# A change to a kernel

A Trainium2 kernel in Tile. Each change is traced through the code before it is run; then its result is given, and at the end why.

## The inputs

From the reference program:

~~~python
D_MODEL = 1024
BATCH = 1
SEQ = 256
DEPTH = 2
GRID_W = 64
CTX_LEN = 256
D_MIX = D_MODEL
MIX_W = D_MIX // 4
EPS = 1e-6
GLA_HEADS = 4
GLA_DK = MIX_W // GLA_HEADS // 2
GLA_DV = MIX_W // GLA_HEADS
GLA_RANK = 16
GLA_GATE_NORM = 16.0
GLA_CHUNK = 16
RET_HEADS = 4
RET_DK = MIX_W // RET_HEADS
RET_DV = MIX_W // RET_HEADS
RET_CHUNK = 64
ROPE_BASE = 10000.0
S5_GROUP_CH = 16
S5_GROUPS = MIX_W // S5_GROUP_CH
S5_STATE = 64
DN_HEADS = 4
DN_DK = MIX_W // DN_HEADS
DN_DV = MIX_W // DN_HEADS
DN_CONV = 5
DN_CHUNK = 64
N_EXPERTS = 16
N_GROUPS = 4
EXPERTS_PER_GROUP = N_EXPERTS // N_GROUPS
TOP_K = 2
D_FF_EXPERT = D_MODEL // 2
N_MOD = 6
D_IN = sum(IN_SIZES)
F32 = jnp.float32
kernel_name = 'hybrid_dit_gla_ret_s5_gdn_moe'
~~~

The reference program's inputs, by name, type and shape:

~~~text
x: float32 [1, 256, 1024]
c: float32 [1, 1024]
ctx: float32 [1, 256, 1024]
c_ctx: float32 [1024]
w_ada: float32 [2, 1024, 6144]
b_ada: float32 [2, 6144]
norm_g: float32 [2, 2, 1024]
w_in: float32 [2, 1024, 3120]
w_out: float32 [2, 1024, 1024]
gla_gk_w: float32 [2, 2, 16, 128]
gla_gk_b: float32 [2, 2, 128]
ret_decay_logit: float32 [2, 2, 4]
s5_lambda_re: float32 [2, 2, 16, 64]
s5_lambda_im: float32 [2, 2, 16, 64]
s5_log_dt: float32 [2, 2, 16]
s5_b_re: float32 [2, 16, 64, 16]
s5_b_im: float32 [2, 16, 64, 16]
s5_c_re: float32 [2, 16, 16, 64]
s5_c_im: float32 [2, 16, 16, 64]
s5_d: float32 [2, 256]
s5_glu_w: float32 [2, 256, 256]
s5_glu_b: float32 [2, 256]
dn_conv_w: float32 [2, 5, 768]
dn_a_log: float32 [2, 2, 4]
dn_dt_bias: float32 [2, 2, 4]
router_w: float32 [1024, 16]
router_b: float32 [16]
moe_w_gate: float32 [2, 16, 1024, 512]
moe_w_up: float32 [2, 16, 1024, 512]
moe_w_down: float32 [2, 16, 512, 1024]
final_norm_g: float32 [1024]
~~~

## The kernel

This version passes the check below. Parts that the changes do not touch are left out, as marked.

~~~python
import numpy as np
import concourse.bass as bass
import concourse.tile as tile
from concourse import mybir
F32 = mybir.dt.float32
F32R = mybir.dt.float32r
BF16 = mybir.dt.bfloat16
I32 = mybir.dt.int32
AF = mybir.ActivationFunctionType
ALU = mybir.AluOpType
AX = mybir.AxisListType
PSUM = bass.MemoryType.PSUM
D = 1024
T = 512
LC = 256
EPS = 1e-6
FLOOR = -43.0
def shape_consts():
    c = {}
    p = np.arange(128)
    u, r = p[:, None], p[None, :]
    c["ident"] = (u == r).astype(np.float32)
# ... lines 23 to 68 left out
class Consts:
    def __init__(self, nc, pool, src):
        blocks = shape_consts()
        n = sum(v.shape[1] for v in blocks.values())
        self.t = pool.tile([128, n], F32, name="consts")
        nc.sync.dma_start(self.t, src)
        self.at = {}
        o = 0
        for k, v in blocks.items():
            self.at[k] = (o, o + v.shape[1])
            o += v.shape[1]
    def __getitem__(self, k):
        a, b = self.at[k]
        return self.t[:, a:b]
    @staticmethod
    def array():
        return np.ascontiguousarray(np.concatenate(list(shape_consts().values()), axis=1).astype(np.float32))
class K:
    def __init__(self, tc, C, ps, u, sm, ring):
        self.tc, self.nc, self.C, self.ps, self.up, self.sm, self.rp = tc, tc.nc, C, ps, u, sm, ring
        self.eps = C["eps"]
        self.track = "a"
        self.cls, self.at = 0, {}
    def bank(self, name, track=None):
        t = track or self.track
        return self.ps.tile([128, 512], F32, name="ps_" + name, tag=t, bufs=BANKS[t])
    def u(self, name, n=1024, track=None):
        t = track or self.track
        return self.up.tile([128, 1024], F32, name=name, tag=t, bufs=TILES[t])[:, :n]
    def order(self, i):
        t = self.tc
        self.at[self.cls] = t.cur_priority
        self.cls = i
        t.cur_priority = self.at.setdefault(i, 100000 * i)
    def ring(self, name="ring", which=0):
        return self.rp.tile([128, 2048], F32, name=name, tag=f"ring{which}", bufs=RINGS[which])
    def exp_ln(self):
        self.tc.keep_in_program_order(self.nc.scalar.preload_act_table_set("natural_log_exp_and_others"))
    def s(self, name, shape, bufs=1):
        return self.sm.tile(shape, F32, name=name, tag=name, bufs=bufs)
def sigmoid(nc, t):
    nc.scalar.activation(t, t, AF.Ln, bias=1.0)
    nc.scalar.activation(t, t, AF.Exp, scale=-1.0)
def gla(k, qT, kT, v, zT, gkw, t0):
    nc, C = k.nc, k.C
    nt = 4 - t0
    q0 = t0 * 128
    NQ = nt * 128
    la = k.u("gla_la").rearrange("p (t n) -> p t n", t=4)
    for half in range(2):
        lo = k.bank("gla")
        lov = lo.rearrange("p (t n) -> p t n", t=2)
        for t in range(2):
            tt = 2 * half + t
            nc.tensor.matmul(lov[:, t], zT[:, tt * 128:(tt + 1) * 128], gkw, start=True, stop=True)
        a = k.u("gla_abs", 512)
        nc.scalar.activation(a, lo, AF.Abs)
        nc.scalar.activation(a, a, AF.Exp, scale=-1.0)
        nc.scalar.activation(a, a, AF.Ln, bias=1.0)
        nc.vector.scalar_tensor_tensor(la[:, 2 * half:2 * half + 2].rearrange("p t n -> p (t n)"), lo, 0.0, a,
                                       op0=ALU.min, op1=ALU.subtract)
    b = k.u("gla_b").rearrange("p (d n) -> p d n", d=2)
# ... lines 131 to 140 left out
    ko = k.u("gla_ko").rearrange("p (d t n) -> p d t n", d=2, t=4)
    nc.gpsimd.tensor_tensor(ko[:, 0], bt[:, 0, :, 127:128].to_broadcast([128, 4, 128]), bt[:, 0], ALU.subtract)
    nc.gpsimd.tensor_tensor(ko[:, 1], bt[:, 1, :, 0:1].to_broadcast([128, 4, 128]), bt[:, 1], ALU.subtract)
    nc.scalar.activation(ko, ko, AF.Exp)
    nc.vector.tensor_tensor(ko, ko, kT.rearrange("p (t n) -> p t n", n=128)[:, None].to_broadcast([128, 2, 4, 128]),
                            ALU.mult)
    S = [{}, {}]
    for d, order in ((0, (0, 1, 2, 3)), (1, (1, 0, 3, 2))):
        kr = k.u("gla_kr", 384)
        p = k.bank("gla")
        for i in range(3):
            nc.tensor.transpose(p[:, i * 128:(i + 1) * 128], ko[:, d, order[i]], C["ident"])
        nc.scalar.activation(kr, p[:, :384], AF.Copy)
        ss = k.u("gla_s", 768).rearrange("p (i n) -> p i n", i=3)
        prev = None
        for i in range(3):
            t = order[i]
            u = k.bank("gla")
            nc.tensor.matmul(u[:, :256], kr[:, i * 128:(i + 1) * 128], v[:, t], start=True, stop=True)
# ... lines 160 to 162 left out
            prev = ss[:, i]
            S[d][order[i + 1]] = prev
    A = []
    for i in range(2):
        a = k.u(f"gla_A{i}", 2 * NQ).rearrange("p (h t r) -> p h t r", h=2, t=nt)
        A += [a[:, 0], a[:, 1]]
    AD = k.u("gla_AD", 4 * nt * 32).rearrange("p (h t r) -> p h t r", h=4, t=nt)
    def level(lv):
# ... lines 171 to 177 left out
        mb = bq[:, 1, :, 1, 0:1].to_broadcast([128, nb, h])
        nc.gpsimd.tensor_tensor(xq[:, :, 1], bq[:, 0, :, 1], mf, ALU.subtract)
        nc.gpsimd.tensor_tensor(xk[:, :, 0], mf, bq[:, 0, :, 0], ALU.subtract)
        nc.gpsimd.tensor_tensor(xq[:, :, 0], bq[:, 1, :, 0], mb, ALU.subtract)
        nc.gpsimd.tensor_tensor(xk[:, :, 1], mb, bq[:, 1, :, 1], ALU.subtract)
        nc.scalar.activation(x, x, AF.Exp)
        nc.vector.tensor_tensor(x[:, 0], x[:, 0], qT, ALU.mult)
# ... lines 185 to 200 left out
    for lvs in ((64, 1, 32, 16), (8, 4, 2)):
        xs = [level(lv) if lv > 1 else (qT, kT[:, q0:]) for lv in lvs]
        for h0 in (0, 2):
            p = [k.bank("gla") for _ in range(2)]
            for n, lv in enumerate(lvs):
                xq, xk = xs[n]
                o = n * nt * 32
                for t in range(nt):
                    for h in (h0, h0 + 1):
                        hp = slice(32 * h, 32 * h + 32)
                        for j in range(4):
                            s0 = t * 128 + j * 32
                            r0 = t * 128 + (j ^ 1) * 32 if lv == 64 else s0
                            nc.tensor.matmul(p[h - h0][32 * j:32 * j + 32, o + t * 32:o + t * 32 + 32],
                                             xk[hp, s0:s0 + 32], xq[hp, r0:r0 + 32], start=True, stop=True)
                for h in (h0, h0 + 1):
# ... lines 217 to 221 left out
                    elif lv == 1:
                        nc.vector.tensor_tensor(AD[:, h], po, C["diag2"][:, None].to_broadcast([128, nt, 32]), ALU.mult)
                    else:
                        m = C[f"glam{lv}"].bitcast(I32)
                        nc.vector.copy_predicated(AD[:, h], m[:, None].to_broadcast([128, nt, 32]), po)
    for h in range(4):
        for j in range(4):
            jp = slice(32 * j, 32 * j + 32)
            nc.gpsimd.tensor_copy(A[h][jp, :, 32 * j:32 * j + 32], AD[jp, h])
    qi = k.u("gla_qi", 2 * NQ).rearrange("p (d n) -> p d n", d=2)
    nc.scalar.activation(qi, b[:, :, q0:], AF.Exp)
# ... lines 233 to 249 left out
def norm_gate(k, oT, gT, dst, center=False):
# ... lines 251 to 258 left out
    nc.scalar.activation(sq, oT, AF.Square)
    nc.scalar.activation(l2, gT, AF.Exp, scale=-1.0)
    nc.scalar.activation(l2, l2, AF.Ln, bias=1.0)
    for i in range(2):
        p = k.bank("norm_gate")
        nc.tensor.matmul(p[:, :n], C["ones64"], sq[:, i], start=True, stop=True)
        nc.scalar.activation(sq[:, i], p[:, :n], AF.Ln, bias=k.eps, scale=1.0 / 64)
    nc.vector.scalar_tensor_tensor(l2, sq, 0.5, l2, op0=ALU.mult, op1=ALU.add)
    nc.scalar.activation(l2, l2, AF.Exp, scale=-1.0)
    nc.gpsimd.tensor_tensor(sq, oT, gT, ALU.mult)
    nc.vector.tensor_tensor(dst, sq, l2, ALU.mult)
def ret(k, qT, kT, v, dlog, t0):
    nc, C = k.nc, k.C
    nt = 4 - t0
    NQ = nt * 128
    lg = k.s("ret_lg", [128, 12])
    a = k.s("ret_a", [128, 12])
    nc.scalar.activation(a, dlog, AF.Abs)
    nc.scalar.activation(a, a, AF.Exp, scale=-1.0)
    nc.scalar.activation(a, a, AF.Ln, bias=1.0)
    nc.vector.scalar_tensor_tensor(lg, dlog, 0.0, a, op0=ALU.min, op1=ALU.subtract)
    dmeq = k.u("ret_dm")
# ... lines 281 to 287 left out
    for d in range(2):
        for hp in range(2):
            i = 8 + 2 * d + hp
            nc.scalar.activation(eq[:, d, hp], C["row_f" if d == 0 else "row_b"], AF.Exp, scale=lg[:, i:i + 1])
    ek = k.s("ret_ek", [128, 8])
    nc.vector.tensor_tensor(ek, C["col8"], lg[:, :8], ALU.mult)
    nc.scalar.activation(ek, ek, AF.Exp)
    cd = k.s("ret_cd", [128, 4])
    nc.scalar.activation(cd, lg[:, 8:], AF.Exp, scale=128.0)
    for x, o in ((kT, 256), (qT, 256 - t0 * 128)):
        m = k.u("ret_m", 512).rearrange("p (a n) -> p a n", a=2)
# ... lines 299 to 303 left out
        nc.vector.tensor_tensor(m, pv, C["rope_s"][:, None].to_broadcast([128, 2, 256]), ALU.mult)
        nc.gpsimd.tensor_tensor(xs, xs, C["rope_c"][:, None].to_broadcast([128, 2, 256]), ALU.mult)
        nc.vector.tensor_tensor(xs, xs, m, ALU.add)
    kr = k.u("ret_kr").rearrange("p (t n) -> p t n", t=4)
# ... lines 308 to 315 left out
    S = [{}, {}]
    for d, order in ((0, (0, 1, 2, 3)), (1, (1, 0, 3, 2))):
        vs = k.u("ret_vs").rearrange("p (t h n) -> p t h n", t=4, h=4)
        nc.gpsimd.tensor_tensor(vs, v.rearrange("p t (h n) -> p t h n", h=4),
                                ek[:, None, 4 * d:4 * d + 4, None].to_broadcast([128, 4, 4, 64]), ALU.mult)
        ss = k.u("ret_s", 768).rearrange("p (i a n) -> p i a n", i=3, a=2)
        prev = None
        for i in range(3):
            t = order[i]
            u = k.bank("ret")
            for hp in range(2):
# ... lines 327 to 335 left out
            prev = s
            S[d][order[i + 1]] = s
    A = []
    for i in range(2):
# ... lines 340 to 358 left out
    for d in range(2):
        nc.gpsimd.tensor_tensor(qi[:, d], qT.rearrange("p a (t n) -> p a t n", n=128),
                                eq[:, d, :, None].to_broadcast([128, 2, nt, 128]), ALU.mult)
    oT = k.u("ret_o", 2 * NQ).rearrange("p (a n) -> p a n", a=2)
# ... lines 363 to 376 left out
def tri_inverse(nc, N, G, X, P):
    def view(t, row, col, n, nr, ncol, step):
        return bass.AP(tensor=t.tensor, offset=t.offset + col * 32 + row,
                       ap=[list(t.ap[0]), [step, n], [32, ncol], [1, nr]])
    nc.vector.tensor_scalar(view(G, 1, 0, 16, 1, 1, 66), view(N, 1, 0, 16, 1, 1, 66), -1.0, None, op0=ALU.mult)
    for b in (2, 4, 8):
        nb = 16 // b
        step = 2 * b * 33
        C, A = view(N, b, 0, nb, b, b, step), view(G, 0, 0, nb, b, b, step)
        B, O = view(G, b, b, nb, b, b, step), view(G, b, 0, nb, b, b, step)
# ... lines 387 to 396 left out
    def dot(eng, out, left, right, nr, ncol, nk, scratch):
        pv = scratch[:, :ncol * nr * nk].rearrange("p (c r k) -> p c r k", c=ncol, r=nr)
        eng.tensor_tensor(pv, left.rearrange("p k r -> p r k")[:, None].to_broadcast([128, ncol, nr, nk]),
                          right[:, :, None].to_broadcast([128, ncol, nr, nk]), ALU.mult)
        if eng is nc.vector:
            eng.tensor_reduce(out, pv, op=ALU.add, axis=AX.X)
        else:
            while nk > 2:
                nk //= 2
                eng.tensor_tensor(pv[:, :, :, :nk], pv[:, :, :, :nk], pv[:, :, :, nk:2 * nk], ALU.add)
            eng.tensor_tensor(out, pv[:, :, :, 0], pv[:, :, :, 1], ALU.add)
    for i, (eng, c0, c1) in enumerate(((nc.vector, 0, 4), (nc.gpsimd, 12, 16), (nc.vector, 4, 8), (nc.vector, 8, 12))):
        xv = X[:, c0 * 16:c1 * 16].rearrange("p (c r) -> p c r", r=16)
        k0 = 8 if c0 >= 8 else 0
        dot(eng, xv, Nn[:, k0:], view(G, k0, c0, 1, 16 - k0, c1 - c0, 1)[:, 0], 16, c1 - c0, 16 - k0, P[i])
        for r0, r1, nk in ((0, 8, 8), (8, 16, 16)):
            dot(eng, view(G, 16 + r0, c0, 1, r1 - r0, c1 - c0, 1)[:, 0],
                view(G, 16 + r0, 16, 1, r1 - r0, nk, 1)[:, 0], xv[:, :, :nk], r1 - r0, c1 - c0, nk, P[i])
def dn(k, dram, xs, cw, gab, prm, t0):
    nc, C = k.nc, k.C
    nt = 4 - t0
    NQ = nt * 128
    g0 = t0 // 2
    ys = {}
    for n in (1, 2, 0):
        x = xs[n]
        s0 = g0 if n == 0 else 0
        o = s0 * 256
        y = k.u("dn_y")
# ... lines 426 to 428 left out
        for i in range(2):
# ... lines 430 to 432 left out
            for j in (0, 1, 3, 4):
                lo, hi = max(0, 2 - j), 256 - max(0, j - 2)
                nc.vector.scalar_tensor_tensor(yi[:, :, lo:hi], xi[:, :, lo + j - 2:hi + j - 2], cw[:, b, j:j + 1],
                                               yi[:, :, lo:hi], op0=ALU.mult, op1=ALU.add)
        e = k.u("dn_e").rearrange("p (a n) -> p a n", a=2)
        yy, ee = ys[n][:, :, o:], e[:, :, o:]
        nc.vector.tensor_scalar(yy, yy, FLOOR, None, op0=ALU.max)
        nc.scalar.activation(ee, yy, AF.Exp, scale=-1.0)
        sigmoid(nc, ee)
        nc.gpsimd.tensor_tensor(yy, yy, ee, ALU.mult)
        if n < 2:
            nc.scalar.activation(ee, yy, AF.Square)
            for i in range(2):
                p = k.bank("dn")
                nc.tensor.matmul(p[:, :512 - o], C["ones64"], ee[:, i], start=True, stop=True)
                nc.scalar.activation(ee[:, i], p[:, :512 - o], AF.Ln, bias=k.eps)
            nc.scalar.activation(ee, ee, AF.Exp, scale=-0.5)
            if n == 0:
                nc.vector.scalar_tensor_tensor(yy, yy, 0.125, ee, op0=ALU.mult, op1=ALU.mult)
            else:
                nc.vector.tensor_tensor(yy, yy, ee, ALU.mult)
    yq, yk, yv = ys[0], ys[1], ys[2]
# ... lines 455 to 471 left out
    nc.scalar.activation(t1, ab, AF.Abs)
    nc.scalar.activation(t1, t1, AF.Exp, scale=-1.0)
    nc.scalar.activation(t1, t1, AF.Ln, bias=1.0)
    nc.vector.scalar_tensor_tensor(ab, ab, 0.0, t1, op0=ALU.max, op1=ALU.add)
    al = k.s("dn_al", [128, 8])
# ... lines 477 to 491 left out
    be = k.s("dn_be", [128, 4, 8])
# ... lines 493 to 497 left out
    for d in range(2):
        fb = "fb"[d]
        w = ww[:, 1024 * d:1024 * d + 1024].rearrange("p (a q r) -> p a q r", a=2, q=16)
        for i, cn in ((0, "dn_b" + fb), (1, "dn_bi")):
            nc.gpsimd.tensor_tensor(w[:, i].rearrange("p (t h) r -> p t h r", t=4),
                                    C[cn][:, None, None].to_broadcast([128, 4, 4, 32]),
                                    la[:, :, 8 * i + 4 * d:8 * i + 4 * d + 4, None].to_broadcast([128, 4, 4, 32]),
# ... lines 505 to 541 left out
    yield
    k.track = "a"
    N, G = k.u("dn_N"), k.u("dn_G")
    nc.sync.dma_start(N, dram[0])
    nc.gpsimd.memset(G, 0.0)
    nc.gpsimd.memset(G[:, ::33], 1.0)
    X = k.u("dn_X", 512)
    P = [p[:, i:i + 1024] for p in (k.ring("dn_P", 1), k.ring("dn_P", 1)) for i in (0, 1024)]
# ... lines 550 to 553 left out
    for d in range(2):
        t = k.ring("dn_bd", 1)
        (nc.gpsimd if d else nc.vector).memset(t, 0.0)
        bd.append([t[:, h * 1024:h * 1024 + 1024].rearrange("p (q n) -> p q n", q=8) for h in range(2)])
    for j in range(4):
# ... lines 559 to 570 left out
    for d in range(2):
        f = slice(4 * d, 4 * d + 4)
        VB = vr if d else k.u("dn_VB").rearrange("p (t h n) -> p t h n", t=4, h=4)
        KO.append(kr if d else KO0)
        for out, src, fac, eng in ((KE, kr, eg[:, 0], nc.vector), (VB, vr, be, nc.gpsimd), (KO[d], kr, eg[:, 1], nc.gpsimd)):
            eng.tensor_tensor(out, src, fac[:, :, f, None].to_broadcast([128, 4, 4, 64]), ALU.mult)
        wt.append(k.u("dn_wt").rearrange("p (a n) -> p a n", a=2))
        for hp in range(2):
            p = k.bank("dn")
            for t in range(4):
                for h in range(2):
                    hh = 2 * hp + h
                    nc.tensor.matmul(p[64 * h:64 * h + 64, t * 128:(t + 1) * 128], KE[:, t, hh],
                                     bd[d][t // 2][:, 4 * (t % 2) + hh], start=True, stop=True)
            nc.scalar.activation(wt[d][:, hp], p, AF.Copy, scale=-1.0)
        u0.append(k.u("dn_u0").rearrange("p (t h n) -> p t h n", t=4, h=4))
        for half in range(2):
# ... lines 588 to 594 left out
    for j in range(4):
        jp = slice(32 * j, 32 * j + 32)
        for d in range(2):
            for h in range(nt // 2):
                nc.gpsimd.tensor_copy(bd[d][h][jp, :, 32 * j:32 * j + 32],
                                      qc[jp, d, 2 * h:2 * h + 2].rearrange("p t h r -> p (t h) r"))
    qi = []
# ... lines 602 to 622 left out
    oo = [k.bank("dn_oo") for _ in range(2)]
    order = [[4 * t + j for t in (0, 1, 2, 3) for j in range(4)],
             [4 * t + j for t in (1, 0, 3, 2) for j in (3, 2, 1, 0)]]
    sb = k.u("dn_s").rearrange("p (d i a n) -> p d i a n", d=2, i=2, a=2)
    sbd = [[sb[:, d, i] for i in range(2)] for d in range(2)]
    nc.gpsimd.memset(sb, 0.0)
    sd = [k.s(f"dn_sd{d}", [128, 2, 64]) for d in range(2)]
    begun = set()
    for n in range(16):
        for d in range(2):
            c = order[d][n]
            t, j = divmod(c, 4)
            jp = slice(32 * j, 32 * j + 32)
            S = sbd[d][n % 2]
# ... lines 637 to 650 left out
        for d in range(2):
            c = order[d][n]
            t, j = divmod(c, 4)
            jp = slice(32 * j, 32 * j + 32)
# ... lines 655 to 661 left out
            for h in range(2):
                hs, hc = slice(64 * h, 64 * h + 64), slice(64 * h, 64 * h + 64)
                if n:
                    nc.gpsimd.tensor_tensor(sd[d][hs], S[hs, :, hc], el[hs, d, :, c, None].to_broadcast([64, 2, 64]),
                                            ALU.mult)
                    nc.vector.tensor_tensor(S1[hs, :, hc], sd[d][hs], pv[hs], ALU.add)
                else:
                    nc.vector.tensor_copy(S1[hs, :, hc], pv[hs])
    oT = k.u("dn_o", 2 * NQ).rearrange("p (a n) -> p a n", a=2)
# ... lines 671 to 679 left out
def cmul(nc, eng, o, a, b, tmp, neg_im=False):
    eng.tensor_tensor(o[0], a[0], b[0], ALU.mult)
    eng.tensor_tensor(tmp, a[1], b[1], ALU.mult)
    eng.tensor_tensor(o[0], o[0], tmp, ALU.subtract)
    eng.tensor_tensor(o[1], a[0], b[1], ALU.mult)
    eng.tensor_tensor(tmp, a[1], b[0], ALU.mult)
    if neg_im:
        nc.vector.scalar_tensor_tensor(o[1], o[1], -1.0, tmp, op0=ALU.mult, op1=ALU.subtract)
    else:
        eng.tensor_tensor(o[1], o[1], tmp, ALU.add)
def s5_steps(k, lam):
    nc = k.nc
    v = nc.vector
    sm = k.s("s5_sm", [128, 18, 32])
    def w(i):
        return sm[:, i]
    TWO_PI = 6.283185307179586
# ... lines 697 to 708 left out
    nc.scalar.activation(su, th, AF.Sin)
    nc.scalar.activation(kk, th, AF.Sin, scale=0.5)
    k.exp_ln()
    v.tensor_tensor(er, lam[:, 0], dt, ALU.mult)
# ... lines 713 to 743 left out
def s5(k, dram, dramk, st, get, bc, dskip, gw, gb, dst, t0):
    nc, C = k.nc, k.C
    v, e = nc.vector, nc.gpsimd
    lr, li, bsr, bsi, r8, c8, s8 = st
    c0 = 32 * (t0 // 2)
# ... lines 749 to 774 left out
    def spread(eng, name, h, src, a0, pp, neg):
        gs = slice(8 * h, 8 * h + 8)
        o = [k.u(name).rearrange("p (g t c) -> p g t c", g=8, t=8) for _ in range(2)]
        tm = k.u("s5_tm").rearrange("p (g t c) -> p g t c", g=8, t=8)
        cmul(nc, eng, o, [src[:, a0 + i, gs, None].to_broadcast([128, 8, 8, 16]) for i in range(2)],
             [pp[:, i, gs, :, None].to_broadcast([128, 8, 8, 16]) for i in range(2)], tm, neg_im=neg)
        return o
    inj = []
    for h in range(2):
        F = spread(e, "s5_F", h, bbv, 0, pin, False)
# ... lines 785 to 794 left out
    ET = []
# ... lines 796 to 798 left out
    for h in range(2):
        E = spread(v, "s5_E", h, bcv, 2, pout, True)
# ... lines 801 to 803 left out
        for s in range(2):
            for q in range(4):
# ... lines 806 to 812 left out
                for i in range(2):
                    nc.tensor.matmul(o[:, 7], bbv[:, i, g], bcv[:, 2, g] if i == 0 else ncim[:, g * 16:g * 16 + 16],
                                     start=i == 0, stop=i == 1)
        for q in range(4):
# ... lines 817 to 822 left out
        T = k.u("s5_T").rearrange("p (g n) -> p g n", g=8)
# ... lines 824 to 826 left out
    W = [k.u("s5_W").rearrange("p (g n) -> p g n", g=16) for _ in range(2)]
    R = k.u("s5_R")
# ... lines 829 to 839 left out
    yield
    k.track = "b"
    su = get()
    d0 = dram[0].rearrange("(s c) (h g n) -> h s g c n", s=8, h=2, g=8)
# ... lines 844 to 849 left out
    I = [k.u("s5_I").rearrange("p (g n) -> p g n", g=16) for _ in range(2)]
# ... lines 851 to 860 left out
    yield
    k.track = "b"
    t = [k.u("s5_t") for _ in range(2)]
    tv = [x.rearrange("p (g n) -> p g n", g=16) for x in t]
# ... lines 865 to 876 left out
    S = W
# ... lines 878 to 886 left out
    for h in range(2):
        E, T = ET[h]
# ... lines 889 to 902 left out
    v.tensor_scalar(z, z, FLOOR / g2, None, op0=ALU.max)
    nc.scalar.activation(z, z, AF.Exp, scale=-g2)
    sigmoid(nc, z)
    e.tensor_tensor(y, y, z, ALU.mult)
    yield
    k.track = "b"
    nc.sync.dma_start(dram[1][:, :16 * nch], y)
    d1 = dram[1][:, :16 * nch].rearrange("(s c) (h g n) -> h s g c n", s=8, h=2, g=8)
# ... lines 911 to 915 left out
    for o in range(2):
# ... lines 917 to 922 left out
        v.tensor_scalar(x, p[:, :n], gb[:, o:o + 1], FLOOR, op0=ALU.add, op1=ALU.max)
        nc.scalar.activation(x, x, AF.Exp, scale=-1.0)
        sigmoid(nc, x)
        v.tensor_tensor(out[:, o].rearrange("p (n s) -> p s n", s=8), yt[:, o], x.rearrange("p (s n) -> p s n", s=8),
                        ALU.mult)
    yield
SECTIONS = dict(gq=(0, 128), gk=(128, 256), gv=(256, 512), gg=(512, 768), gz=(768, 800), rq=(800, 1056), rk=(1056, 1312),
                rv=(1312, 1568), rg=(1568, 1824), su=(1824, 2080), dq=(2080, 2336), dk=(2336, 2592), dv=(2592, 2848),
                dg=(2848, 3104), ab=(3104, 3120))
LOADS = (("dk",), ("dv",), ("dq",), ("ab", "gz"), ("gv",), ("gq", "gk"), ("su",), ("rk",), ("rq",), ("rv",), ("gg",), ("dg",),
         ("rg",))
CAPS = (128, 96)
def width(load):
    return sum(SECTIONS[n][1] - SECTIONS[n][0] for n in load)
def small_params(a):
    def per_part(x):
        x = np.asarray(x)
        return np.moveaxis(x.reshape(-1, 128), 1, 0)
    def everywhere(x):
        x = np.asarray(x).reshape(1, -1)
        return np.broadcast_to(x, (128, x.size))
# ... lines 944 to 954 left out
    lam = [np.asarray(a[n]).transpose(1, 3, 0, 2) for n in ("s5_lambda_re", "s5_lambda_im")]
    lam.append(np.repeat(np.asarray(a["s5_log_dt"]).transpose(1, 0, 2)[:, None], 64, 1))
    blocks["lam"] = np.stack(lam, 2).reshape(128, 96)
    for i in range(2):
        d = np.zeros((4, 32, 4, 16), np.float32)
        dd = np.asarray(a["s5_d"])[i].reshape(4, 4, 16)
        for c in range(16):
            d[:, c, :, c] = dd[:, :, c].T
        blocks[f"skip{i}"] = d.reshape(128, 64)
        blocks[f"glu_b{i}"] = per_part(np.asarray(a["s5_glu_b"])[i])
        dl = np.asarray(a["ret_decay_logit"])[i]
        blocks[f"ret{i}"] = np.concatenate(
            [everywhere(dl), np.repeat(dl.reshape(2, 2, 2).transpose(2, 0, 1).reshape(2, 4), 64, 0)], 1)
        blocks[f"dn{i}"] = np.concatenate([everywhere(np.asarray(a["dn_dt_bias"])[i]),
                                           everywhere(np.asarray(a["dn_a_log"])[i])], 1)
        blocks[f"cw{i}"] = np.asarray(a["dn_conv_w"])[i].T.reshape(6, 128, 5).transpose(1, 0, 2).reshape(128, 30)
    blocks["router_b"] = everywhere(a["router_b"])
    blocks["router_w"] = np.asarray(a["router_w"]).reshape(8, 128, 16).transpose(1, 0, 2).reshape(128, 128)
    return blocks
def arrays(a):
    a = {n: np.asarray(x) for n, x in a.items()}
    out = {"consts": Consts.array()}
    out["params"] = np.concatenate(list(small_params(a).values()), 1)
    xx = np.concatenate([a["ctx"][0], a["x"][0]], 0)
    out["xT"] = xx.T.reshape(8, 128, 512).transpose(1, 0, 2).reshape(128, 4096)
    out["w_ada"] = a["w_ada"].reshape(2, 2, 4, 128, 12, 512).transpose(0, 4, 1, 3, 2, 5).reshape(24, 2, 128, 2048)
    w = a["w_in"].reshape(2, 8, 128, 3120)
    for j, load in enumerate(LOADS):
        cols = np.concatenate([w[..., SECTIONS[n][0]:SECTIONS[n][1]] for n in load], -1)
        out[f"w_in{j}"] = cols.transpose(0, 2, 1, 3).reshape(2, 128, -1)
    out["w_out"] = a["w_out"].reshape(2, 8, 128, 4, 256).transpose(0, 3, 2, 1, 4).reshape(8, 128, 2048)
    g = a["moe_w_gate"].reshape(32, 2, 4, 128, 512).transpose(0, 1, 3, 2, 4).reshape(32, 2, 128, 2048)
    u = a["moe_w_up"].reshape(32, 2, 4, 128, 512).transpose(0, 1, 3, 2, 4).reshape(32, 2, 128, 2048)
    d = a["moe_w_down"].reshape(32, 4, 128, 2, 512).transpose(0, 3, 2, 1, 4).reshape(32, 2, 128, 2048)
    out["w_moe"] = np.concatenate([g, u, d], 1)
    gk = np.zeros((2, 33, 256), np.float32)
    gk[:, :16, :128] = a["gla_gk_w"][:, 0]
    gk[:, 16:32, 128:] = a["gla_gk_w"][:, 1]
    gk[:, 32] = a["gla_gk_b"].reshape(2, 256)
    out["gkw"] = gk
    bc = []
    for n in ("s5_b_re", "s5_b_im"):
        bc.append(np.tile(a[n].transpose(0, 2, 1, 3).reshape(2, 64, 256), (1, 2, 1)))
    for n in ("s5_c_re", "s5_c_im"):
        bc.append(np.tile(a[n].transpose(0, 3, 1, 2).reshape(2, 64, 256), (1, 2, 1)))
    out["s5_bc"] = np.stack(bc, 2).reshape(2, 128, 1024)
    out["glu_w"] = a["s5_glu_w"].reshape(2, 2, 128, 256).transpose(0, 2, 1, 3).reshape(2, 128, 512)
    return {n: np.ascontiguousarray(x, dtype=np.float32) for n, x in out.items()}
def mods(k, P, sc, w, mod, layer, part):
    nc, C = k.nc, k.C
    p = k.bank("mods", "p")
    for r in range(2):
        for j in range(4):
            nc.tensor.matmul(p[32 * j:32 * j + 32], sc[:, 4 * r + j], w[r][:, j], start=r == 0, stop=r == 1)
    a = k.s("mods", [128, 512])
    nc.scalar.activation(a, p, AF.Copy)
    q = k.bank("mods", "p")
    for j in range(4):
        nc.tensor.matmul(q[:, 2 * j:2 * j + 2], a[:, j * 128:(j + 1) * 128], C["pick"], start=True, stop=True)
    o = 48 * layer + 4 * part
    nc.vector.tensor_tensor(mod[:, 4 * part:4 * part + 4], q[:, :8].rearrange("p (a b) -> p a b", b=2),
                            P["b_ada"][:, o:o + 4][:, :, None].to_broadcast([128, 4, 2]), ALU.add)
def rstd(k, xT, lo, hi):
    nc, C = k.nc, k.C
    n = hi - lo
    p = k.bank("rstd")
    for r in range(4):
        sq = k.u("sq", 2 * n).rearrange("p (a n) -> p a n", a=2)
        nc.scalar.activation(sq, xT.t[r].rearrange("p (a n) -> p a n", a=2)[:, :, lo:hi], AF.Square)
        for e in range(2):
            j = 2 * (r % 2) + e
            nc.tensor.matmul(p[32 * j:32 * j + 32, :n], C["ones"][:, :32], sq[:, e], start=r < 2, stop=r >= 2)
    s = k.u("rs", n)
    nc.scalar.activation(s, p[:, :n], AF.Copy)
    q = k.bank("rstd")
    nc.tensor.matmul(q[:, :n], C["ones"], s, start=True, stop=True)
    r = k.u("rstd", n)
    nc.scalar.activation(r, q[:, :n], AF.Ln, bias=k.eps, scale=1.0 / (32 * D))
    nc.scalar.activation(r, r, AF.Exp, scale=-0.5)
    return r
class Rows:
    def __init__(self, k, name, n, track="w"):
        self.n, self.per = n, 1024 // n
        self.t = [k.u(name, track=track) for _ in range(8 // self.per)]
    def __call__(self, i, a=0, b=None):
        o = (i % self.per) * self.n
        return self.t[i // self.per][:, o + a:o + (self.n if b is None else b)]
def modulate(k, xT, hT, g, mod, shift, lo):
    nc = k.nc
    A = k.s("mod_A", [128, 8, 2], bufs=2)
    nc.vector.scalar_tensor_tensor(A, mod[:, 8 * shift + 8:8 * shift + 16], 1.0, g[:, :, None].to_broadcast([128, 8, 2]),
                                   op0=ALU.add, op1=ALU.mult)
    r = rstd(k, xT, lo, T)
    for i in range(8):
        h = hT(i)
        (nc.vector if i % 2 else nc.gpsimd).tensor_tensor(h, xT(i, lo), r, ALU.mult)
        for s in range(2):
            a, b = (0, LC) if s else (LC, T)
            if a >= lo:
                nc.vector.tensor_scalar(h[:, a - lo:b - lo], h[:, a - lo:b - lo], A[:, i, s:s + 1],
                                        mod[:, 8 * shift + i, s:s + 1], op0=ALU.mult, op1=ALU.add)
def project(k, hT, w, load, t0, take, late):
    nc = k.nc
    o = 0
    for name in load:
        n = SECTIONS[name][1] - SECTIONS[name][0]
        if name in ("gv", "rv", "ab"):
            n2 = n + 32 if name == "ab" else n
            per = 2 if n2 == 256 else 4
            for t in range(0, 4, per):
                p = k.bank("project", "p")
                for tt in range(per):
                    for i in range(8):
                        nc.tensor.matmul(p[:, tt * n2:(tt + 1) * n2], hT(i, (t + tt) * 128, (t + tt + 1) * 128),
                                         w[:, i, o:o + n2], start=i == 0, stop=i == 7)
                take(name, t, p)
        elif name != "gz":
            q0 = t0 * 128 if name in ("gq", "rq", "dq", "gg", "rg", "dg") else 0
            for b in range(n // 128):
                p = k.bank("project", "p")
                for i in range(8):
                    nc.tensor.matmul(p[:, :T - q0], w[:, i, o + b * 128:o + b * 128 + 128], hT(i, q0), start=i == 0,
                                     stop=i == 7)
                take(name, b, p[:, :T - q0])
        o += n
def mixers(k, I, P, S, modulated, load_w, between, layer):
    nc, C = k.nc, k.C
    t0 = 2 * layer
    NQ = T - t0 * 128
    got, out = {}, {}
    abz = k.s("abz", [128, 4, 48])
    def take(name, b, p):
        n = p.shape[-1]
        if name in ("dk", "dv", "dq", "rk", "rq"):
            if b == 0:
                got[name] = k.u(name, 2 * n)
            nc.scalar.activation(got[name][:, b * n:(b + 1) * n], p, AF.Copy, scale=0.125 if name == "rq" else 1.0)
        elif name in ("gq", "gk"):
            if "gqk" not in got:
                got["gqk"] = k.u("gqk")
            got[name] = got["gqk"][:, 512:] if name == "gk" else got["gqk"][:, :n]
            nc.scalar.activation(got[name], p, AF.Copy, scale=32.0 ** -0.5 if name == "gq" else 1.0)
        elif name == "ab":
            nc.vector.tensor_copy(abz.rearrange("p t n -> p (t n)"), p[:, :192])
        elif name in ("gv", "rv"):
            if b == 0:
                got[name] = k.u(name)
            nc.scalar.activation(got[name][:, b * 256:b * 256 + 512], p, AF.Copy)
        elif name in ("gg", "rg", "dg"):
            if b == 0:
                got[name] = k.u("mix_" + name, 2 * n, track="w")
            nc.vector.tensor_scalar(got[name][:, b * n:(b + 1) * n], p, FLOOR, None, op0=ALU.max)
        else:
            if b == 0:
                got[name] = k.u(name)
            nc.scalar.activation(got[name][:, b * 512:(b + 1) * 512].rearrange("p (s n) -> p s n", s=8),
                                 p.rearrange("p (n s) -> p s n", s=8), AF.Copy)
    def two(name):
        return got[name].rearrange("p (a n) -> p a n", a=2)
    def four(name):
        return got[name].rearrange("p (t n) -> p t n", t=4)
    def proj(name):
        k.track = "b" if name[0] in "gs" else "a"
        j = [name in load for load in LOADS].index(True)
        project(k, hT, load_w(j), LOADS[j], t0, take, None)
        between()
    def gate(o, g, center=False):
        g = two(g)
        norm_gate(k, o, g, g, center)
        return g
    def s5_in():
        k.track = "b"
        return got["su"].rearrange("p (h s n) -> p h s n", h=2, s=8)
    def s5_out():
        out["s5"] = k.u("mix_s5", 2 * NQ, track="w").rearrange("p (a n) -> p a n", a=2)
        return out["s5"]
    k.track = "b"
    bc = k.u("s5_bc")
    nc.sync.dma_start(bc, I["s5_bc"][layer])
    def glu_w():
        gw = k.u("glu_w", 512)
        nc.sync.dma_start(gw, I["glu_w"][layer])
        return gw.rearrange("p (h n) -> p h n", h=2)
    m_s5 = s5(k, S["dram"][2:4], S["dram5"], S["s5"][layer], s5_in, bc.rearrange("p (a n) -> p a n", a=4),
              P[f"skip{layer}"].rearrange("p (s c) -> p s c", s=4), glu_w, P[f"glu_b{layer}"], s5_out, t0)
    next(m_s5)
    hT = modulated()
    for n in ("dk", "dv", "dq", "ab"):
        proj(n)
    m_dn = dn(k, S["dram"][:2], [two(n) for n in ("dq", "dk", "dv")], P[f"cw{layer}"].rearrange("p (b j) -> p b j", j=5),
              abz[:, :, :16], P[f"dn{layer}"], t0)
    k.order(1)
    next(m_dn)
    o_dn = next(m_dn)
    k.order(0)
    proj("su")
    k.order(1)
    next(m_s5)
    k.order(2)
    for n in ("gv", "gq"):
        proj(n)
    k.order(3)
    proj("dg")
    k.order(1)
    k.track = "a"
    o_dn = gate(o_dn, "dg")
    next(m_s5)
    k.track = "b"
    k.order(2)
    zg = k.u("gla_zg", 768)
    zT, gkw = zg[:33, :512], zg[:33, 512:]
    q = k.bank("zT")
    for t in range(4):
        nc.tensor.transpose(q[:32, t * 128:(t + 1) * 128], abz[:, t, 16:], C["ident"])
    nc.vector.tensor_copy(zT[:32], q[:32])
    nc.gpsimd.memset(zT[32:33], 1.0)
    nc.sync.dma_start(gkw, I["gkw"][layer])
    o_gla = gla(k, got["gq"], got["gk"], four("gv"), zT, gkw, t0)
    k.order(3)
    proj("gg")
    k.track = "b"
    k.order(2)
    o_gla = gate(o_gla, "gg")
    k.order(1)
    next(m_s5)
    k.order(3)
    for n in ("rk", "rv", "rq", "rg"):
        proj(n)
    k.order(2)
    k.track = "a"
    o_ret = ret(k, two("rq"), two("rk"), four("rv"), P[f"ret{layer}"], t0)
    o_ret = gate(o_ret, "rg", center=True)
    k.order(4)
    return [o_gla, o_ret, out["s5"], o_dn]
def out_project(k, ws, mix, xT, mod, t0):
    nc = k.nc
    q0 = t0 * 128
    for m in range(8):
        w = ws[m // 2]
        p = k.bank("out_project", "ap"[m % 2])
        o = (m % 2) * 128
        for i in range(8):
            nc.tensor.matmul(p[:, :T - q0], w[:, i, o:o + 128], mix[i // 2][:, i % 2], start=i == 0, stop=i == 7)
        for s in range(2):
            a, b = (0, LC) if s else (LC, T)
            if a >= q0:
                nc.vector.scalar_tensor_tensor(xT(m, a, b), p[:, a - q0:b - q0], mod[:, 16 + m, s:s + 1], xT(m, a, b),
                                               op0=ALU.mult, op1=ALU.add)
def route(k, h2, P, nt, cap):
    nc, C = k.nc, k.C
    v = nc.vector
    buf = k.u("rt")
    x, sel, ms, eq, oh1, oh2, rank, t = (buf[:, i * 64:i * 64 + nt * 16].rearrange("p (t e) -> p t e", t=nt)
                                         for i in range(8))
    rsel, cwo = (k.s(n, [128, 4, 16])[:, :nt] for n in ("rt_rsel", "rt_cwo"))
    p = k.bank("route")
    pv = p[:, :nt * 16].rearrange("p (t e) -> p t e", t=nt)
    rw = P["router_w"].rearrange("p (i e) -> p i e", i=8)
    for tt in range(nt):
        for i in range(8):
            nc.tensor.matmul(pv[:, tt], h2(i, tt * 128, (tt + 1) * 128), rw[:, i], start=i == 0, stop=i == 7)
    v.tensor_scalar(x, pv, FLOOR, None, op0=ALU.max)
    nc.scalar.activation(x, x, AF.Exp, scale=-1.0)
    v.tensor_scalar(x, x, 1.0, None, op0=ALU.add)
    v.reciprocal(x, x)
    v.tensor_tensor(sel, x, P["router_b"][:, None].to_broadcast([128, nt, 16]), ALU.add)
    pr = buf[:, 512:512 + nt * 24].rearrange("p (t g e) -> p t g e", t=nt, g=4)
    sv = sel.rearrange("p t (g e) -> p t g e", g=4)
    for i, (l, r) in enumerate(((sv[..., 0:2], sv[..., 2:4]), (sv[..., 0::2], sv[..., 1::2]),
                                (sv[..., 0:2], sv[..., 3:1:-1]))):
        v.tensor_tensor(pr[..., 2 * i:2 * i + 2], l, r, ALU.add)
    g = k.s("rt_g", [128, 4, 4])[:, :nt]
    m = k.s("rt_m", [128, 4])[:, :nt]
    v.tensor_reduce(g, pr, op=ALU.max, axis=AX.X)
    def first_max(o, src, w):
        n = src.shape[-1]
        mb = m[:, :, None].to_broadcast([128, nt, n])
        v.tensor_reduce(m, src, op=ALU.max, axis=AX.X)
        v.tensor_tensor(o, src, mb, ALU.is_equal)
        v.tensor_tensor(o, o, w[:, None].to_broadcast([128, nt, n]), ALU.mult)
        v.tensor_reduce(m, o, op=ALU.max, axis=AX.X)
        v.tensor_tensor(o, o, mb, ALU.is_equal)
# ... lines 1237 to 1251 left out
        nc.tensor.matmul(pv[:, tt], C["before"], t[:, tt], start=tt == 0, stop=True)
# ... lines 1253 to 1257 left out
    mxi = k.sm.tile([128, 1], I32, name="rt_mxi", tag="rt_mxi", bufs=2)
# ... lines 1259 to 1282 left out
    slot = k.sm.tile([128, 2, 4], I32, name="rt_slot", tag="rt_slot", bufs=2)
    v.tensor_copy(slot[:, :, :nt], r)
    return rsel, slot, wm, cwo, mxi
def moe(k, I, P, S, h2, xT, mod, load_e, layer):
# ... lines 1287 to 1289 left out
    q0 = T - nt * 128
    k.track = "b"
    rsel, slot, wm, cwo, mxi = route(k, h2, P, nt, cap)
    hi, lo = [], []
    for t in range(nt):
        a, b = k.u("h2_hi", track="a"), k.u("h2_lo", track="a")
        hi.append(a.bitcast(F32R))
        lo.append(b.bitcast(F32R))
        for half in range(2):
            p = k.bank("moe")
# ... lines 1300 to 1302 left out
            nc.scalar.activation(hi[t][:, c], p, AF.Copy)
            nc.vector.tensor_tensor(lo[t][:, c], p, a[:, c], ALU.subtract)
    def split(w):
        his, l = [], k.ring("w_lo", 1).bitcast(F32R)
        for i in range(2):
            c = slice(1024 * i, 1024 * i + 1024)
            h = k.u("w_hi", track="w")
            nc.scalar.activation(h.bitcast(F32R), w[:, c], AF.Copy)
            nc.vector.tensor_tensor(l[:, c], w[:, c], h, ALU.subtract)
            his += [h.bitcast(F32R)[:, :512], h.bitcast(F32R)[:, 512:]]
        return [(his[i], l[:, 512 * i:512 * i + 512]) for i in range(4)]
    def product(p, xs, ws, first, last):
        n = len(ws)
        for i, ((xh, xl), (wh, wl)) in enumerate(zip(xs, ws)):
            nc.tensor.matmul(p, xh, wh, start=first and i == 0, stop=False)
            nc.tensor.matmul(p, xh, wl, start=False, stop=False)
            nc.tensor.matmul(p, xl, wh, start=False, stop=last and i == n - 1)
    def gather(e):
# ... lines 1321 to 1324 left out
        for half in range(2):
            d = slice(512 * half, 512 * half + 512)
            p = k.bank("gather", "a")
            for t in range(nt):
                nc.tensor.matmul(p[:cap], sel[:, t], hi[t][:, d], start=t == 0, stop=False)
                nc.tensor.matmul(p[:cap], sel[:, t], lo[t][:, d], start=False, stop=t == nt - 1)
            if half:
                nc.vector.tensor_copy(xr[:cap, d], p[:cap])
            else:
                nc.scalar.activation(xr[:cap, d], p[:cap], AF.Copy)
        x = [k.u("xe").rearrange("p (i s) -> p i s", i=8)[:, :, :cap] for _ in range(2)]
# ... lines 1336 to 1345 left out
    def into(xs, e, j):
        p = k.bank("up", "p")[:cap]
        for half in range(2):
            product(p, xs[4 * half:4 * half + 4], split(load_e(e, j + half)), half == 0, half == 1)
        return p
    Y = S["Y"][layer]
    xs = gather(0)
    pg = into(xs, 0, 0)
    for e in range(16):
# ... lines 1355 to 1371 left out
        for half in range(2):
# ... lines 1373 to 1375 left out
            if half:
                nc.vector.tensor_copy(o, p[:cap])
            else:
                nc.scalar.activation(o, p[:cap], AF.Copy)
        nc.scalar.dma_start(Y[e * cap:(e + 1) * cap], y[:cap])
    acc = []
    for t in range(nt):
        ya, yb = k.u("ya"), k.u("yb")
        for i, o in ((0, ya), (1, yb)):
            nc.gpsimd.indirect_dma_start(out=o, out_offset=None, in_=Y,
                                         in_offset=bass.IndirectOffsetOnAxis(ap=slot[:, i, t:t + 1], axis=0))
        nc.scalar.activation(ya, ya, AF.Copy, scale=wm[:, 0, t:t + 1])
        nc.vector.scalar_tensor_tensor(ya, yb, wm[:, 1, t:t + 1], ya, op0=ALU.mult, op1=ALU.add)
        acc.append(ya)
    n = nc.values_load(mxi[:1], min_val=0, max_val=T)
    with k.tc.If(n > cap):
        NT = nt * 128
        hx = Rows(k, "hx", NT)
        for i in range(8):
            p = k.bank("moe")
            for t in range(nt):
                for j, src in enumerate((hi, lo)):
                    nc.tensor.matmul(p[:, t * 128:(t + 1) * 128], src[t][:, i * 128:(i + 1) * 128].bitcast(F32), C["ident"],
                                     start=j == 0, stop=j == 1)
# ... lines 1400 to 1431 left out
    for t in range(nt):
        for half in range(2):
# ... lines 1434 to 1437 left out
            for i in range(4):
                m = 4 * half + i
                x = xT(m, q0 + t * 128, q0 + t * 128 + 128)
                s = 1 if q0 + t * 128 < LC else 0
                nc.vector.scalar_tensor_tensor(x, p[:, i * 128:(i + 1) * 128], mod[:, 40 + m, s:s + 1], x, op0=ALU.mult,
                                               op1=ALU.add)
def trunk(tc, I, out):
    nc = tc.nc
    from contextlib import ExitStack
    with ExitStack() as st:
        pool = lambda n, b, **kw: st.enter_context(tc.tile_pool(name=n, bufs=b, **kw))
        pp, ring, u, sm = pool("pp", 1), pool("ring", 1), pool("u", 1), pool("sm", 1)
        ps, dr = pool("ps", 1, space=PSUM), pool("dr", 1, space=bass.MemoryType.DRAM)
# ... lines 1451 to 1453 left out
        pt = pp.tile([128, sum(shapes.values())], F32, name="params")
# ... lines 1455 to 1458 left out
        C = Consts(nc, pp, I["consts"])
        k = K(tc, C, ps, u, sm, ring)
        def load(src, n=2048, which=0):
            w = k.ring(which=which)
            nc.sync.dma_start(w[:, :n], src)
            return w
        def rows(src):
            x = Rows(k, "xT", T, "b")
            for i, t in enumerate(x.t):
                nc.sync.dma_start(t, src[:, 1024 * i:1024 * i + 1024])
            return x
        xT = rows(I["xT"])
        mod = [pp.tile([128, 48, 2], F32, name=f"mod{i}") for i in range(2)]
        S = dict(dram=[dr.tile([128, 1024], F32, name=f"scratch{i}") for i in range(4)],
                 dram5=[dr.tile([16, 8, 240], F32, name=f"scratch5{i}") for i in range(2)],
                 xT=dr.tile([128, 4096], F32, name="xT_kept"),
                 Y=[dr.tile([16 * CAPS[i], 1024], F32, name=f"Y{i}") for i in range(2)])
        S["s5"] = s5_steps(k, P["lam"].rearrange("p (a g) -> p a g", a=3))
        sc = pp.tile([128, 8, 32], F32, name="sc")
        cs, cv = k.s("cs", [128, 16]), P["c"]
        nc.vector.tensor_scalar(cs, cv, FLOOR, None, op0=ALU.max)
        nc.scalar.activation(cs, cs, AF.Exp, scale=-1.0)
        nc.vector.tensor_scalar(cs, cs, 1.0, None, op0=ALU.add)
        nc.vector.reciprocal(cs, cs)
        nc.gpsimd.memset(sc, 0.0)
        nc.vector.tensor_tensor(sc[:, :, :2], cv.rearrange("p (i s) -> p i s", s=2), cs.rearrange("p (i s) -> p i s", s=2),
                                ALU.mult)
        todo = [(i, j) for i in range(2) for j in range(12)]
        def condition():
            i, j = todo.pop(0)
            w = [load(I["w_ada"][12 * i + j, h]).rearrange("p (i n) -> p i n", i=4) for h in range(2)]
            mods(k, P, sc, w, mod[i], i, j)
        for _ in range(4):
            condition()
        for layer in range(2):
            t0 = 2 * layer
            g = P["norm_g"].rearrange("p (l n i) -> p l n i", l=2, n=2)
            def load_w(j):
                n = 8 * width(LOADS[j])
                return load(I[f"w_in{j}"][layer], n)[:, :n].rearrange("p (i n) -> p i n", i=8)
            def between():
                if todo:
                    condition()
            def modulated():
                k.track = "a"
                hT = Rows(k, "hT", T)
                modulate(k, xT, hT, g[:, layer, 0], mod[layer], 0, 0)
                return hT
            if layer:
                for i, t in enumerate(xT.t):
                    nc.sync.dma_start(S["xT"][:, 1024 * i:1024 * i + 1024], t)
            mix = mixers(k, I, P, S, modulated, load_w, between, layer)
            ws = [load(I["w_out"][4 * layer + i]).rearrange("p (i n) -> p i n", i=8) for i in range(4)]
            xT = rows(S["xT"] if layer else I["xT"])
            out_project(k, ws, mix, xT, mod[layer], t0)
            k.track = "a"
            hT = Rows(k, "h2", T - t0 * 128)
            modulate(k, xT, hT, g[:, layer, 1], mod[layer], 3, t0 * 128)
            moe(k, I, P, S, hT, xT, mod[layer], lambda e, i: load(I["w_moe"][16 * layer + e, i]), layer)
        k.track = "b"
        r = rstd(k, xT, LC, T)
        for h in range(2):
            o = k.u("out").rearrange("p (i n) -> p i n", i=4)
            for i in range(4):
                nc.vector.scalar_tensor_tensor(o[:, i], xT(4 * h + i, LC), P["final_g"][:, 4 * h + i:4 * h + i + 1], r,
                                               op0=ALU.mult, op1=ALU.mult)
            nc.sync.dma_start(out[:, h * 1024:h * 1024 + 1024].rearrange("p (i n) -> p i n", i=4), o)
TILES = dict(a=8, b=16, w=8)
BANKS = dict(a=4, b=2, p=2)
RINGS = (3, 3)
def build(nc, shapes):
    I = {n: nc.dram_tensor("in_" + n, list(s), F32, kind="ExternalInput").ap() for n, s in shapes.items()}
    out = nc.dram_tensor("out", [128, 2048], F32, kind="ExternalOutput").ap()
    with tile.TileContext(nc) as tc:
        trunk(tc, I, out)
def kernel(**inputs):
    import concourse.bacc as bacc
    from concourse.bass_utils import run_bass_kernel_spmd
    arr = arrays(inputs)
    nc = bacc.Bacc("TRN2", target_bir_lowering=False, num_devices=1)
    build(nc, {n: x.shape for n, x in arr.items()})
    r = run_bass_kernel_spmd(nc, [{"in_" + n: x for n, x in arr.items()}], core_ids=[0])
    o = r.results[0]["out"]
    return np.ascontiguousarray(o.reshape(128, 8, 256).transpose(2, 1, 0).reshape(1, 256, 1024))
~~~

## The check

Each version is built for the chip and then run in the instruction-level simulator with its race detector on. The run must end, and the outputs must be finite and agree with the reference within bounds. A version can fail by a data race, a semaphore race, a deadlock, NaN or inf, wrong values, a read of memory that it has not written, or a refusal by the build. The simulator fills memory that was never written with NaN and refuses most reads of bytes that still belong to an earlier tile. Tile gives a tile its slot at its first write; tiles of one tag take their slots in the order in which the code first writes them, while other ready work may be reordered; a deadlock over slots is found when the kernel is built. The race detector takes semaphore waits and drains, with what follows from them, as order. Queue order serves between TensorE's matmuls and transposes, except in the row-tile case below; on another engine it does not order a compute instruction's write after an earlier compute instruction's read, whatever the distance. It also counts as data races, when nothing orders them, two engines on one PSUM bank and 32-partition quadrant, reads included; two matmuls from different row tiles of one tiling mode into one bank and quadrant; and two Pool instructions in which different Q7 cores both read or both write the same 16 partitions, the cores being counted from each operand's start partition. A wait on an engine's compute instruction covers its earlier compute instructions. Most reads of SBUF or PSUM bytes last written under another tensor's name are refused, padding included.

## Change 1, to the kernel above

~~~diff
--- before.py
+++ after.py
@@ -1047,12 +1047,12 @@
     r = rstd(k, xT, lo, T)
     for i in range(8):
         h = hT(i)
-        (nc.vector if i % 2 else nc.gpsimd).tensor_tensor(h, xT(i, lo), r, ALU.mult)
+        nc.vector.tensor_tensor(h, xT(i, lo), r, ALU.mult)
         for s in range(2):
             a, b = (0, LC) if s else (LC, T)
             if a >= lo:
-                nc.vector.tensor_scalar(h[:, a - lo:b - lo], h[:, a - lo:b - lo], A[:, i, s:s + 1],
-                                        mod[:, 8 * shift + i, s:s + 1], op0=ALU.mult, op1=ALU.add)
+                nc.scalar.activation(h[:, a - lo:b - lo], h[:, a - lo:b - lo], AF.Identity, scale=A[:, i, s:s + 1],
+                                     bias=mod[:, 8 * shift + i, s:s + 1])
 def project(k, hT, w, load, t0, take, late):
     nc = k.nc
     o = 0
@@ -1137,8 +1137,11 @@
         return gw.rearrange("p (h n) -> p h n", h=2)
     m_s5 = s5(k, S["dram"][2:4], S["dram5"], S["s5"][layer], s5_in, bc.rearrange("p (a n) -> p a n", a=4),
               P[f"skip{layer}"].rearrange("p (s c) -> p s c", s=4), glu_w, P[f"glu_b{layer}"], s5_out, t0)
+    k.order(0)
+    hT = modulated()
+    k.order(1)
     next(m_s5)
-    hT = modulated()
+    k.order(0)
     for n in ("dk", "dv", "dq", "ab"):
         proj(n)
     m_dn = dn(k, S["dram"][:2], [two(n) for n in ("dq", "dk", "dv")], P[f"cw{layer}"].rearrange("p (b j) -> p b j", j=5),
~~~

### Trace

1. The diff, in order.
- `modulate`, first line: the multiply into `h` goes to VectorE for all eight `i`; even ones were on GpSimd. Buffers: `hT` (tag "w"), `xT` (tag "b"), `rstd` tile (tag "a").
- `modulate`, inner loop: the affine becomes a ScalarE `AF.Identity`, with `scale=A[:, i, s:s + 1]` and `bias=mod[:, 8 * shift + i, s:s + 1]`.
- `mixers`: `k.order(0)` and `hT = modulated()` now precede the first `next(m_s5)`, which runs under `k.order(1)`; then `k.order(0)` before the projections. No line there sets `k.track`.

2. Is the ScalarE form legal and equal? The Trainium skill states that ACTIVATE computes func(scale * in + bias), with per-partition pointer operands allowed. Both are `[128, 1]` fp32 in SBUF, and the result is h*A + mod, as before. Identity is a filler function of 1 ULP budget. For layer 0, `lo=0`: s=0 covers columns 256:512, s=1 covers 0:256. For `lo=256` only s=0 runs, columns 0:256. The ranges are unchanged.

3. Who writes `A`, `mod` and `r` first? `A` is written by `scalar_tensor_tensor` at the head of `modulate`; `mod[0]` columns 0 to 15 come from the four `condition()` calls (4 columns each); `r` comes from `rstd`. The VectorE-to-ScalarE dependency through `h` is between tracked tile accesses, and Tile emits its semaphores. No race arises here.

4. `order` by hand in layer 0: `cls` is 0, so `k.order(0)` stores and restores the same priority; then class 1 starts at 100000, and class 0 resumes. In layer 1 the class on entry is 4, and `modulated` moves to class 0. That alters priorities only; dependencies remain.

5. Which track does the first part of `s5` now use? Before, `k.track = "b"` preceded `bc`, and nothing intervened before `next(m_s5)`. Now `modulated` executes `k.track = "a"` first; `Rows(k, "hT", T)` passes "w" explicitly and `rstd` leaves the track alone. `order` does not touch it either. So `next(m_s5)` starts with "a". The printed head of `s5` sets no track; each later part does, after its `yield`. Lines 749 to 774 and several other pieces are left out, so an assignment there cannot be excluded; the printed body inherits the caller's track.

6. Count tag "a" tiles that outlive that first part, with `TILES = dict(a=8, b=16, w=8)`. `spread` returns two `k.u(name)` tiles; `E` therefore holds 2 per `h`, 4 in all. `T = k.u("s5_T")` adds 1 per `h`, 2 in all. The later `E, T = ET[h]` shows that these are read after two yields. `W` adds 2, kept by the later `S = W`. That makes 4 + 2 + 2 = 8, all slots. `R = k.u("s5_R")` is a ninth first write, behind the others in the same tag.

7. Can `R` get a slot? Transients `s5_F` and `s5_tm` free theirs, but the eight of step 6 end only with the third part's reads. If `R` is only short-lived and reaches a slot before all eight are taken, is that possible? `R` is created after both `W` and both `ET` entries; Tile gives slots at first write, in code order for writes. `W`'s first writes are in lines left out, so the exact interleaving of `W` and `R` is not visible.

8. Does the build progress even if `R` does find a slot? Next comes `proj("dk")`: `got[name] = k.u(name, 2 * n)` on "a" waits for one of the eight. Its source banks come from `k.bank("project", "p")`, with `BANKS` giving 2 to "p". First trip: banks for b=0 and b=1 fill; their ScalarE copies have no destination slot. `dv`, `dq`, `ab` and the `mods` banks queue behind in tag "p".
The last link is `proj("su")`, which also needs a "p" bank after those. The second and third `s5` parts need `su`. So the slots wait for `s5`'s third part, that for `su`, `su` for "p" banks, and those banks for the copy into `dk`, which waits for the slots. The cycle is closed.

9. Had the tiles stayed on "b": `xT` 4, `bc` 1 and nine more make 14 of 16 before transients; `modulated` ahead of them also lets `xT` be finished with earlier. Tag "w" holds four `hT` tiles in both orders. PSUM tag "a" has 4 banks, more than the 2 of "b", and `rstd`'s are freed. Nothing fails there.

10. Ranking: the arithmetic is sound, and no unordered access appears. The inherited track puts at least eight long-lived `s5` tiles into the eight-slot tag that `dk` needs first. That should be found as a slot deadlock during the build; the unseen lines 749 to 774 are the main doubt.

Verdict before the run: it deadlocks (chance of passing: 14 in 100).

### Result

The version deadlocked.

~~~text
DeadlockException: Deadlock detected!
Tile dn_al_7762 (needed by I-7763, InstActivation from kernel.py::477) is waiting for a slot of tag 'dn_al' (without tag= or offset=, a tile's tag is its name) of pool 'sm' (bufs=1); all of that tag's slots are held by dn_al_911.
Tile ret_lg_9627 (needed by I-9632, InstTensorScalarPtr from kernel.py::279) is waiting for a slot of tag 'ret_lg' (without tag= or offset=, a tile's tag is its name) of pool 'sm' (bufs=1); all of that tag's slots are held by ret_lg_3254.
Tile s5_pout_7174 (needed by I-7177, InstTensorCopy from kernel.py::766) is waiting for a slot of tag 's5_pout' (without tag= or offset=, a tile's tag is its name) of pool 'sm' (bufs=1); all of that tag's slots are held by s5_pout_323.
Tile ps_mods_646 (needed by I-647, InstMatmult from kernel.py::1008) is waiting for a slot of tag 'p' of pool 'ps' (bufs=2); all of that tag's slots are held by ps_project_621, ps_project_632.
Tile ring_686 (needed by I-687, InstDMACopy from kernel.py::1466) is waiting for a slot of tag 'ring0' of pool 'ring' (bufs=3); all of that tag's slots are held by ring_642, ring_644, ring_663.
Tile s5_E_414 (needed by I-419, InstTensorTensor from kernel.py::684) is waiting for a slot of tag 'a' of pool 'u' (bufs=8); all of that tag's slots are held by s5_E_413, s5_bb_332, s5_bz_410, s5_inj_349, s5_inj_362, s5_inj_384, s5_inj_397, s5_tm_415.
If the tiles on a line above must be live at the same time, raise bufs= for their tag or give some of them another tag.
  line 1542, in kernel: build(nc, {n: x.shape for n, x in arr.items()})
  line 1535, in build: with tile.TileContext(nc) as tc:
~~~

## Trying a fix

Step 5 found it: `modulated()` leaves `k.track` at "a" for `next(m_s5)`. The message confirms tag 'a' of pool 'u', bufs=8: s5_E_414, wanted at line 684, waits behind eight `s5` tiles, s5_E_413 to s5_tm_415. Restoring "b" after the moved call mends this.

~~~diff
--- before.py
+++ after.py
@@ -1140,4 +1140,5 @@
     k.order(0)
     hT = modulated()
+    k.track = "b"
     k.order(1)
     next(m_s5)
~~~

The first part of `s5` returns to tag "b", with 16 slots and 2 banks, the tag it had in the passing kernel, and `xT` is read earlier than before. The four `hT` tiles stay within tag "w". The other waits in the message should follow from this one. What remains is a fault hidden by the build: the ScalarE affine or the new priorities in layer 1, and a rounding change that reaches the router. Chance of passing: 86 in 100.

The patched version passed the check.

The run confirms that the tag alone stood in the way: with it restored the build ends, and the ScalarE affine and the earlier `modulated()` pass too, though the patched version was not run on a chip. The patch cures the fault and adds no order. It gives up no part of the change.

## Why change 1 failed

The rule is in the kernel's `u` and in the message: `t = track or self.track` picks the tag when the tile is made, and that tag's slots must cover all that is live together, scratch tiles included. Before the change `modulated()` ran after the first part of `s5`, so the `k.track = "b"` set ahead of `bc` still stood for that part.

On a chip. The build stops while the instructions are being ordered, so no program exists and nothing reaches a chip.

The trace in hindsight. Step 5 decided it: the inherited "a" track. The cycle drawn afterwards has other holders and another ninth tile than the reported one; its links through `su`, the "p" banks and `dk` stand.

Step 6: "That makes 4 + 2 + 2 = 8, all slots" and "`R = k.u("s5_R")` is a ninth first write". The eight holders are one `bb`, four `inj`, one `bz`, one `E` and one `tm`; the ninth is the second `E`, ahead of `T`, `W` and `R`. The lines that create the `bb`, `bz` and `inj` tiles are not printed.

Step 7: "Transients `s5_F` and `s5_tm` free theirs" holds for the earlier ones, which are not among the holders. It leaves out that the `s5_tm` of the `E` spread is live, and takes a slot, when the second `E` is first written.

Step 8 sends the cycle through "`s5`'s third part"; the blocked write is already inside the first part's `cmul`, and the `inj` holders wait for the second part. Its two filled "p" banks match the message.

Step 9's "14 of 16" leaves out `bb`, `bz` and `inj`; the pass of the patched version settles that "b" suffices.

To carry over. When a call that sets shared state such as `k.track` is moved ahead of a generator's first `next`, check which tag that part's tiles now draw from, and count the tiles live at each write, scratch tiles included, against that tag's slots.
